# A change to a kernel

A Trainium2 kernel in raw Bass. Each change is traced through the code before it is run; then its result is given, and at the end why.

## The inputs

From the reference program:

~~~python
D_MODEL = 1024
BATCH = 1
SEQ = 512
DEPTH = 2
N_A_LAYERS = DEPTH // 2
N_B_LAYERS = DEPTH - N_A_LAYERS
SSM_GROUP = 16
SSM_GROUPS = D_MODEL // SSM_GROUP
SSM_STATE = 64
SSM_CHUNK = 128
DT_MIN = 1e-3
DT_MAX = 1e-1
HEAD_DIM = 64
N_HEADS = D_MODEL // HEAD_DIM
N_KV_HEADS = N_HEADS // 4
GQA_GROUP = N_HEADS // N_KV_HEADS
WINDOW = 128
ATTN_BLOCK = 128
ROPE_THETA = 500000.0
ROT_DIM = HEAD_DIM // 4
D_FF = 4 * D_MODEL
PLE_DIM = 256
RMS_EPS = 1e-6
NEG_INF = -1e30
RET_HEADS = 8
RET_DK = 64
RET_DV = 128
RET_CHUNK = 128
CONV_W = 1024
CONV_K = 3
MLA_HEADS = 8
MLA_NOPE = 128
MLA_ROPE = 64
MLA_DV = 128
Q_LORA = 384
KV_LORA = 256
ROPE_BASE = 10000.0
EPS = 1e-6
N_EVEN = (DEPTH + 1) // 2
N_ODD = DEPTH // 2
RET_QK = RET_HEADS * RET_DK
RET_V = RET_HEADS * RET_DV
EVEN_SPLITS = (RET_QK, RET_QK, RET_V, RET_V, CONV_W, CONV_W, CONV_W, CONV_W)
EVEN_IN = sum(EVEN_SPLITS)
EVEN_MIX = RET_V + CONV_W
MLA_QK = MLA_NOPE + MLA_ROPE
MLA_V = MLA_HEADS * MLA_DV
def setup_inputs(seed=0):
    out = dict(first_inputs(seed))
    for name, value in second_inputs(seed + 1).items():
        if name != "x":
            out[name + "_2"] = value
    return out
def setup_inputs(seed=0):
    import zlib
    import numpy as np
    out = dict(_drawn_inputs(seed))
    spreads = {}
    factors = {'norm_mix': 3.442,
     'ssm_lambda_re': 8.0,
     'kv_norm': 5.161,
     'attn_sinks': 3.323,
     'norm_ple': 8.0,
     'post_norm_2': 2.852,
     'even_conv_b_2': 8.0,
     'ret_gn_2': 5.016,
     'q_a_norm_2': 8.0,
     'kv_a_norm_2': 4.708}
    for name, (base, spread) in spreads.items():
        noise = np.random.default_rng([zlib.crc32(name.encode()), seed]).standard_normal(out[name].shape)
        drawn = base * np.exp(spread * noise) if base else spread * noise
        out[name] = __import__('jax').numpy.asarray(drawn.astype(out[name].dtype))
    for name, factor in factors.items():
        out[name] = (out[name] * factor).astype(out[name].dtype)
    return out
~~~

## The kernel

This version passes the check below. Parts that the changes do not touch are left out, as marked.

~~~python
from contextlib import ExitStack
import numpy as np
import concourse.bass as bass
from concourse import mybir
F32 = mybir.dt.float32
FR = mybir.dt.float32r
I32 = mybir.dt.int32
ALU = mybir.AluOpType
ACT = mybir.ActivationFunctionType
AX_X = mybir.AxisListType.X
P = 128
TOK = 512
D = 1024
KT = D // P
# ... lines 15 to 19 left out
GR, GH, NST = 64, 16, 64
ST = P // GH
# ... lines 22 to 27 left out
HD, NKV, GQA, WIN = 64, 4, 4, 128
NB = TOK // P
RH, RDK = 8, 64
MH, MN, MR = 8, 128, 64
QL, KL = 384, 256
RING = 4
SLOTS = 4
SLOTS1 = 6
LEAD = RING - 1
HIDDEN = ("BC", "AC")
# ... lines 38 to 46 left out
S0, SEG0, OUT0, NSTR, SEGS = {}, {}, {}, {}, {}
_s = _g = _o = 0
for _name, _n, _k in PHASES:
    S0[_name], SEG0[_name], OUT0[_name], NSTR[_name], SEGS[_name] = _s, _g, _o, _n, _k
    _s, _g, _o = _s + _n, _g + _n * _k, _o + N_OUT.get(_name, _n * _k)
NS = _s
assert NS % RING == 0
XT = {}
_x = 0
for _name, _n in [("p0", 2), ("y", 8), ("mlp0", 8), ("hid0_0", 8), ("hid0_1", 8), ("hid0_2", 8), ("hid0_3", 8), ("gate0", 8),
                  ("kvq", 16), ("o", 8), ("p1", 2), ("mlp1", 8), ("hid1_0", 8), ("hid1_1", 8), ("hid1_2", 8), ("hid1_3", 8),
                  ("gate1", 8), ("even", 8), ("conv", 8), ("ret", 8), ("odd", 8), ("lat", 5), ("oo", 8)]:
    XT[_name] = _x
# ... lines 60 to 66 stand in the diff
NCC = _c
GC = {}
_c = 0
for _name, _n in [("mix1", 8), ("kvn", 8), ("mlp0", 8), ("mlp1", 8), ("ple0", 8), ("ple1", 8), ("fin", 8), ("pre0", 8), ("pre1", 8),
                  ("post0", 8), ("post1", 8), ("gn", 8), ("qa", 3), ("kva", 2), ("cw", 24), ("cb", 8), ("sink", 16)]:
    GC[_name] = slice(_c, _c + _n)
    _c += _n
# ... lines 74 to 82 left out
        self.eng, self.sem, self.n, self.at = eng, sem, 0, None
    def now(self):
        return self.n if self.at is None else self.n + self.at[0] * self.at[1]
    def link(self, ins):
        ins.then_inc(self.sem, 1)
        self.n += 1
        self.eng.wait_ge(self.sem, self.now())
    def each(self, i, per):
        self.at, self.first = (i, per), self.n
# ... lines 92 to 94 left out
def program(nc, a):
    with ExitStack() as top:
        def sem(name):
            return top.enter_context(nc.semaphore(name))
        def area(stack, name, shape, dt=F32):
            return stack.enter_context(nc.sbuf_tensor(name, shape, dt))
        ps = top.enter_context(nc.psum_tensor("ps", [P, 8, 512], F32))
        NRM, SX, SY, SZ = 4, 5, 6, 7
        QB = (SZ, NRM)
        raw = area(top, "raw", [P, RING, D])
        cst = area(top, "cst", [P, NCC])
# ... lines 106 to 143 left out
        with ExitStack() as p0:
            X = {"P": tuple(area(p0, "P" + part, [P, 2, TOK], FR) for part in "hl")}
        h = area(main, "h", [P, KT, TOK])
        rcos = area(main, "rcos", [P, TOK])
        rsin = area(main, "rsin", [P, TOK])
        ev = area(main, "ev", [P, 2, TOK])
        sg = area(main, "sg", [P, TOK])
        sq = area(main, "sq", [P, TOK])
        acc = area(main, "acc", [P, TOK])
# ... lines 153 to 155 left out
        def pair(stack, name, tiles=KT):
            X[name] = (area(stack, name + "h", [P, tiles, TOK], FR), area(stack, name + "l", [P, tiles, TOK], FR))
        pair(main, "A")
        with ExitStack() as st:
# ... lines 160 to 163 left out
            with ExitStack() as st2:
                q1 = area(st2, "q1", [P, 8, TOK])
                k1 = area(st2, "k1", [P, 2, TOK + P])
                kv1 = area(st2, "kv1", [P, 4, TOK])
                v1 = area(st2, "v1", [P, NB, 256])
                rope1 = area(st2, "rope1", [P, 2, TOK])
# ... lines 170 to 172 left out
            with ExitStack() as st2:
                q2 = area(st2, "q2", [P, 4, TOK])
                k2 = area(st2, "k2", [P, 4, TOK])
                v2 = area(st2, "v2", [P, NB, D])
                sgr = area(st2, "sgr", [P, KT, TOK])
                cu = area(st2, "cu", [P, TOK + 2])
                cy = area(st2, "cy", [P, TOK])
# ... lines 180 to 190 stand in the diff
            qr = area(st, "qr", [P, 4, TOK])
            krz = area(st, "krz", [P, 2, TOK])
            kr = krz[:, 0, :]
# ... lines 194 to 196 left out
            with ExitStack() as st2:
# ... lines 198 to 205 left out
        evac = sem("evac")
# ... lines 207 to 212 left out
        sq_made = sem("sq_made")
        hsq_made = sem("hsq_made")
        nrm_ps = sem("nrm_ps")
# ... lines 216 to 222 stand in the diff
        dve_ch, act_ch = sem("dve_ch"), sem("act_ch")
        in_cst, in_lam, in_bc, in_x, in_d = sem("in_cst"), sem("in_lam"), sem("in_bc"), sem("in_x"), sem("in_d")
        in_h, in_p, in_pos = sem("in_h"), sem("in_p"), sem("in_pos")
        in_a1, in_rt, in_cm = sem("in_a1"), sem("in_rt"), sem("in_cm")
        fin, out_sem = sem("fin"), sem("out_sem")
        tabs, ang, sq_x, ss_x, ss_ps, std_x, u_ready = (sem(n) for n in ("tabs", "ang", "sq_x", "ss_x", "ss_ps", "std_x", "u_ready"))
# ... lines 229 to 235 left out
        sc_ps, sc_out, p_ready, pt_ps, pt_ready, o_ps, o_out = (sem(n) for n in ("sc_ps", "sc_out", "p_ready", "pt_ps", "pt_ready", "o_ps", "o_out"))
# ... lines 237 to 239 left out
        def C(name):
            return cst[:, CC[name]]
        def gain(name, m):
            return gp[:, GC[name].start + m:GC[name].start + m + 1]
# ... lines 244 to 246 left out
        PAIRS = U1 // 2
        U3 = MH * NB
        MSCALE = float(MN + MR) ** -0.5
# ... lines 250 to 287 left out
        MX, NG, SUM, RC = range(4)
# ... lines 289 to 293 left out
        def _(sp):
            sp.dma_start(lam[:, :, :], a["lam"]).then_inc(in_lam, 16)
            sp.dma_start(cst[:, :], a["cst"]).then_inc(in_cst, 16)
            sp.dma_start(gp[:, :], a["gp"]).then_inc(in_cst, 16)
            sp.dma_start(bB[:, :, :], a["bc"][:, 0:2, :]).then_inc(in_bc, 16)
            sp.dma_start(u[:, :, :], a["xch"]).then_inc(in_x, 16)
            sp.dma_start(gch[:, :], a["gch"]).then_inc(in_d, 16)
            sp.dma_start(blk[:, :], a["blk"]).then_inc(in_d, 16)
            sp.dma_start(bC[:, :, :], a["bc"][:, 2:4, :]).then_inc(in_bc, 16)
            sp.dma_start(d16[:, :, :], a["d16"]).then_inc(in_d, 16)
            for r in range(RING):
                sp.dma_start(raw[:, r, :], a["w"][r, :, :]).then_inc(raw_in[r], 16)
            def change_over(dst, src, done):
                for b in range(2):
                    sp.dma_start(dst[64 * b:64 * b + 64, :], src[64 - 64 * b:128 - 64 * b, :]).then_inc(done, 16)
            for sl in range(NSL):
                sp.wait_ge(v_sb, sl + 1)
                if sl:
                    sp.wait_ge(z_ready, sl)
                change_over(vsw, vsb, vp)
                if sl == NSL - 2:
                    sp.wait_ge(e_ready, NSL)
                    sp.dma_start(p_raw, a["p"][0, :, :, :]).then_inc(in_p, 16)
                sp.wait_ge(z_ready, sl + 1)
                if sl:
                    sp.wait_ge(s_ready, sl)
                change_over(zsw, z2, zp)
            toeplitz(sp, 1, range(ST))
            sp.wait_ge(s_ready, NSL)
            sp.dma_start(rcos[:, :].bitcast(I32), a["pos"].partition_broadcast(P)).then_inc(in_pos, 16)
            def next_strip(i, r):
                sp.wait_ge(lo_ready, RING * i + (r - RING + 1))
                sp.dma_start(raw[:, r, :], a["w"][RING * i + r, :, :]).then_inc(raw_in[r], 16)
            for r in range(RING):
                next_strip(1, r)
            sp.wait_ge(y_ps, NSL)
# ... lines 330 to 338 stand in the diff
                sp.wait_ge(fin, m + 1)
                sp.dma_start(a["out"][m, :, :], h[:, m, :]).then_inc(out_sem, 16)
            sp.wait_ge(out_sem, 16 * KT)
        @block.gpsimd
        def _(pool):
# ... lines 344 to 353 left out
                nc.gpsimd.tensor_tensor(X["P"][1][:, k, :], p_raw[:, k, :], X["P"][0][:, k, :].bitcast(F32), ALU.subtract).then_inc(x_lo, 1)
# ... lines 355 to 360 left out
        def _(act):
# ... lines 362 to 419 left out
            for sl in range(NSL):
# ... lines 421 to 432 left out
                nc.scalar.copy(vsb[:, :], ps[:, SX, :]).then_inc(v_sb, 1)
# ... lines 434 to 443 left out
            def gelu(half):
                pair, b = half // 2, half % 2
                act.wait_ge(y_ps, half + 1)
# ... lines 447 to 468 left out
            ahead("proj0", 0)
            ahead("proj0", 1)
# ... lines 471 to 477 stand in the diff
                ahead("glu", 2 * m + 1)
                o = OUT0["glu"] + 2 * m
# ... lines 480 to 482 left out
                high("A", m, h[:, m, :], gain("mlp0", m))
                answer(nc.scalar.activation(sq[:, :], h[:, m, :], ACT.Square))
            def mlp(layer):
                root(D)
                for kind, c in (("up", 0), ("up", 1), ("down", 0), ("up", 2), ("down", 1), ("up", 3), ("down", 2), ("down", 3)):
                    name = f"{kind}{layer}_{c}"
                    if kind == "up":
                        dst = X[HIDDEN[layer][c % 2]][0]
                        with act.Fori(0, 8 // RING) as i:
                            for j in range(RING):
                                ahead_loop(name, i, j)
                                act.wait_ge(evac, OUT0[name] + RING * i + j + 1)
                                nc.scalar.activation(sg[:, :], ev[:, 0, :], ACT.Square)
                                nc.scalar.activation(dst[:, RING * i + j, :], ev[:, 0, :], ACT.Square).then_inc(x_hi, 1)
# ... lines 497 to 501 left out
                    else:
                        for m in range(KT):
                            ahead(name, m)
                            act.wait_ge(evac, OUT0[name] + m + 1)
                            high("B", m, h[:, m, :], gain(f"ple{layer}", m))
                            answer(nc.scalar.activation(sq[:, :], h[:, m, :], ACT.Square))
            def gate(layer):
                ahead(f"gate{layer}", 0)
                root(D)
                for m in range(KT):
# ... lines 512 to 515 left out
                    act.wait_ge(evac, OUT0[f"gate{layer}"] + m + 1)
# ... lines 517 to 546 left out
            def exp1(pair):
                asked()
                for un in (2 * pair, 2 * pair + 1):
                    for n in range(2):
                        last = nc.scalar.activation(sm1[:, un % SLOTS1, n, :], sm1[:, un % SLOTS1, n, :], ACT.Exp, bias=stats(un, NG)[:, n:n + 1],
                                                    scale=float(HD) ** -0.5, accum_out=stats(un, SUM)[:, n:n + 1])
# ... lines 553 to 588 left out
            E0 = OUT0["even"]
# ... lines 590 to 667 left out
            def exp3(un):
                n, q0 = (un % NB + 1) * P, 8 * (un % SLOTS)
                asked()
                answer(nc.scalar.activation(sm3[:, un % SLOTS, 0:n], sm3[:, un % SLOTS, 0:n], ACT.Exp, bias=cols[:, q0 + 1:q0 + 2],
                                            scale=MSCALE, accum_out=cols[:, q0 + 2:q0 + 3]))
# ... lines 673 to 696 left out
        def _(pe):
# ... lines 698 to 704 left out
            def short_strip(name, l, per, k_tiles, x, xt, x0=0, banks=None):
                slot = (S0[name] + l) % RING
                pe.wait_ge(lo_ready, S0[name] + l + 1)
                for q in range(per):
                    o = OUT0[name] + per * l + q
                    bank = o % RING if banks is None else banks[q]
# ... lines 711 to 724 left out
                        last = nc.tensor.transpose(ps[:, 2 + half, g * P:(g + 1) * P], E[:, sl % 2, 4 * half + g, :], C("ident"))
# ... lines 726 to 748 left out
            def outputs_of(pair):
# ... lines 750 to 754 left out
                for g in range(SG):
                    half = 2 * pair + g // 4
# ... lines 757 to 772 left out
                    last = nc.tensor.transpose(ps[:, SY + t // 4, t % 4 * P:(t % 4 + 1) * P], yt[:, pair % 2, t, :, :].rearrange("p g h -> p (g h)"), C("ident"))
# ... lines 774 to 784 left out
            def strip(name, l, j, x, xt, step=1, each=None):
                slot, bank = (S0[name] + j) % RING, (OUT0[name] + j) % RING
# ... lines 787 to 795 left out
            def first_strips(name, n, x, xt, step=1, each=None):
                pe.wait_ge(lo_ready, S0[name] + n)
                pe.wait_ge(evac, OUT0[name] + n - RING)
# ... lines 799 to 806 left out
            def strip_part(name, l, part, x, bank=NRM, ahead=0):
                slot = (S0[name] + l) % RING
                if part == 0:
                    pe.wait_ge(lo_ready, S0[name] + l + 1)
                    pe.wait_ge(evac, OUT0[name] + l - ahead)
# ... lines 812 to 817 left out
                last = nc.tensor.matmul(ps[:, NRM, :], C("ones"), squares[k % 2][:, :], start=(k == 0), stop=(k == KT - 1))
# ... lines 819 to 829 left out
            def norm(src=None, bank=NRM):
                nrm[0] += 1
                pe.wait_ge(ssq_ready, nrm[0])
                nc.tensor.matmul(ps[:, bank, :], C("ones"), acc[:, :] if src is None else src, start=True, stop=True).then_inc(nrm_ps, 1)
            def mlp(layer):
                for kind, c in (("up", 0), ("up", 1), ("down", 0), ("up", 2), ("down", 1), ("up", 3), ("down", 2), ("down", 3)):
                    if kind == "up":
                        strips(f"up{layer}_{c}", MLP_IN[layer], XT[f"mlp{layer}"], between=None if c else norm)
# ... lines 838 to 845 stand in the diff
                return last
            short_strip("proj0", 1, 4, 2, "P", XT["p0"])
            strips("glu", "B", XT["y"], n=16)
            mlp(0)
            first_strips("kv", 3, "A", XT["kvq"])
# ... lines 851 to 872 stand in the diff
                if pair:
                    pe.wait_ge(sc_out, pair)
                for k in range(2):
                    n = pair % 2 * 2 + k
                    for b in range(2):
                        r = slice(64 * b, 64 * b + 64)
                        last = nc.tensor.matmul(ps[:, b, k * 256:(k + 1) * 256], q1[r, m, n * P:(n + 1) * P],
                                                k1[r, m // 4, n * P:(n + 2) * P], start=True, stop=True)
                last.then_inc(sc_ps, 1)
            def values1(pair):
# ... lines 883 to 888 left out
                for k in range(2):
                    n = pair % 2 * 2 + k
                    for kb in range(2):
                        if n + kb == 0:
                            continue
                        for b in range(2):
                            v = v1[:, n + kb - 1, m // 4 * P + 64 * b:m // 4 * P + 64 * b + 64]
                            last = nc.tensor.matmul(ps[64 * b:64 * b + 64, SX + m % 2, n * P:(n + 1) * P], v,
# ... lines 897 to 899 left out
            for half in range(2):
                for part in range(2):
                    query_half(1, half, part)
# ... lines 903 to 918 stand in the diff
                if pair:
                    pe.wait_ge(pt_ready, 2 * pair)
                for un in (2 * pair, 2 * pair + 1):
                    for k in range(4):
                        last = nc.tensor.transpose(ps[:, 2 + un % 2, k * P:(k + 1) * P], sm1[:, un % SLOTS1, k // 2, k % 2 * P:(k % 2 + 1) * P], C("ident"))
                    last.then_inc(pt_ps, 1)
# ... lines 925 to 931 left out
            def even(l):
                strip("even", l, l, "C", XT["even"])
            first_strips("even", 3, "C", XT["even"])
            nrm[0] += 1
            norm(acc2)
            nc.tensor.matmul(ps[:, SX, :], C("ones"), acc[:, :], start=True, stop=True).then_inc(nrm_ps, 1)
            for l in range(3, 8):
# ... lines 939 to 947 stand in the diff
                        pe.wait_ge(vt_done, 2 + m - 1)
                    transposes(ev[:, (m - 1) % 2, :], SZ).then_inc(vt_ps, 1)
            pe.wait_ge(evac, OUT0["even"] + 16)
            pe.wait_ge(vt_done, 2 + 7)
            transposes(ev[:, 1, :], SZ).then_inc(vt_ps, 1)
            with pe.Fori(0, 8 // RING) as i:
                for j in range(RING):
                    strip("even", 16 + RING * i + j, 16 + j, "C", XT["even"])
            pe.wait_ge(rope_done, 18)
            pe.wait_ge(vt_done, 10)
            def ret_scores(jp):
# ... lines 959 to 961 left out
                transposes(k2[:, jp, :], SX).then_inc(rk_ps, 1)
# ... lines 963 to 1001 left out
            with pe.Fori(0, 2) as i:
                for j in range(8):
                    slot, bank = (S0["eout"] + j) % RING, (OUT0["eout"] + j // 2) % RING
                    pe.wait_ge(lo_ready, S0["eout"] + j + 1 + 8 * i)
                    if j % 2 == 0:
                        pe.wait_ge(evac, OUT0["eout"] + j // 2 - RING + 1 + 4 * i)
                    x, xt = ("A", XT["conv"]) if j % 2 == 0 else ("C", XT["ret"])
                    for k in range(KT):
                        if j < 2:
                            pe.wait_ge(x_lo, xt + k + 1)
                        last = product(slot, k, bank, X[x][0][:, k, :], X[x][1][:, k, :], j % 2 == 0 and k == 0, j % 2 == 1 and k == KT - 1)
                    last.then_inc(seg_done, 1)
            norm()
            first_strips("odd", 2, "A", XT["odd"], each=add_squares)
            for l in range(2, NSTR["odd"]):
# ... lines 1017 to 1023 stand in the diff
            norm()
            for l in range(NSTR["kvb"]):
                short_strip("kvb", l, 4, 2, "L", XT["lat"], 3)
# ... lines 1027 to 1033 stand in the diff
                    pe.wait_ge(vt_done, 10 + m - 1)
                else:
                    pe.wait_ge(vt_done, 10)
                transposes(sm3[:, m % SLOTS, :], (SZ, NRM)[m % 2]).then_inc(vt_ps, 1)
            pe.wait_ge(evac, OUT0["mgate"])
            def scores3(un):
                hh, n = un // NB, un % NB
                pe.wait_ge(rope_done, 19 + hh // 2 + 1)
                if un >= 2:
                    pe.wait_ge(sc_out, PAIRS + un - 1)
                keys, qs = (n + 1) * P, slice(n * P, (n + 1) * P)
                nc.tensor.matmul(ps[:, un % 2, 0:keys], qn[:, hh, qs], kn[:, hh, 0:keys], start=True, stop=False)
                nc.tensor.matmul(ps[:, un % 2, 0:keys], qr[:, hh // 2, qs], krz[:, hh % 2, 0:keys], start=False, stop=True).then_inc(sc_ps, 1)
# ... lines 1047 to 1059 left out
            for un in range(U3):
# ... lines 1061 to 1066 left out
                transposes(sm3[:, un % SLOTS, :], 2 + un % 2, un % NB + 1).then_inc(pt_ps, 1)
# ... lines 1068 to 1073 left out
        def _(dve):
# ... lines 1075 to 1126 left out
            while m < ST:
                ab_r, ab_i = (over(pw[:, m, :], 1, m) for pw in (pwr, pwi))
                s1, s2 = (bt[:, k * 256:k * 256 + GR * m].rearrange("p (r g) -> p r g", r=m) for k in range(2))
                cmul(pwr[:, m + 1:2 * m + 1, :], pwi[:, m + 1:2 * m + 1, :], pwr[:, 1:m + 1, :], pwi[:, 1:m + 1, :], ab_r, ab_i, s1, s2)
                m *= 2
            s1, s2 = (bt[:, k * 512:k * 512 + GR * ST].rearrange("p (r g) -> p r g", r=ST) for k in range(2))
# ... lines 1133 to 1196 left out
            for sl in range(NSL):
                if sl in (NSL // 2, NSL - 1):
                    b = int(sl == NSL - 1)
                    dve.wait_ge(k_out, b + 1)
                    V.tensor_tensor(kst[0:GH, b, :, :], kst[0:GH, b, :, :], skip[:, b, :, :], ALU.add).then_inc(kst_ready, 1)
# ... lines 1202 to 1215 left out
            def bank(name, o):
                return ps[:, (OUT0[name] + o) % RING, :]
            def low(dst, m, src, g=None):
                xs[0] += 1
                dve.wait_ge(x_hi, xs[0])
                hi, lo = X[dst][0][:, m, :].bitcast(F32), X[dst][1][:, m, :]
                if g is None:
                    V.tensor_tensor(lo, src, hi, ALU.subtract).then_inc(x_lo, 1)
                else:
                    V.scalar_tensor_tensor(lo, src, g, hi, ALU.mult, ALU.subtract).then_inc(x_lo, 1)
            adds = [0]
            def start_sum():
                V.memset(acc[:, :], 0.0).then_inc(acc_add, 1)
                adds[0] += 1
            def add_square(last):
                dve.wait_ge(acc_add, adds[0])
                V.tensor_tensor(acc[:, :], acc[:, :], sq[:, :], ALU.add).then_inc(ssq_ready if last else acc_add, 1)
                adds[0] += not last
            def root(dst=rstd):
                nrm[0] += 1
                dve.wait_ge(nrm_std, nrm[0])
                ch.link(V.reciprocal(dst[:, :], std[:, :]))
# ... lines 1238 to 1244 stand in the diff
                V.tensor_tensor(dst, s1, s2, ALU.add).then_inc(rope_done, 1)
            def feature_lows(pair):
# ... lines 1247 to 1259 left out
            for m in range(4):
                out_ready("proj0", m)
                V.tensor_copy(ple[:, m, :], ps[:, (0, 1, NRM, SX)[m], :]).then_inc(evac, 1)
            feature_lows(3)
            for m in range(4, KT):
                out_ready("proj0", m)
                V.tensor_copy(ple[:, m, :], bank("proj0", m)).then_inc(evac, 1)
# ... lines 1267 to 1273 left out
            for m in range(KT + 1):
# ... lines 1275 to 1280 left out
                if m < KT:
                    answered()
                    out_ready("glu", 2 * m + 1)
                    V.tensor_tensor(ev[:, 0, :], bank("glu", 2 * m + 1), sg[:, :], ALU.mult).then_inc(evac, 2)
# ... lines 1285 to 1288 left out
            def mlp(layer):
                root()
                for kind, c in (("up", 0), ("up", 1), ("down", 0), ("up", 2), ("down", 1), ("up", 3), ("down", 2), ("down", 3)):
# ... lines 1292 to 1308 left out
                    else:
                        dve.wait_ge(evac, OUT0[name])
                        start_sum()
                        for m in range(KT):
                            out_ready(name, m)
                            V.tensor_tensor(h[:, m, :], bank(name, m), h[:, m, :], ALU.add).then_inc(evac, 1)
                            dve.wait_ge(evac, OUT0[name] + m + 1)
# ... lines 1316 to 1318 left out
            def gate(layer):
# ... lines 1320 to 1322 left out
                    ch.link(V.tensor_tensor(finpre, gp[:, GC["fin"]], gp[:, GC["pre0"]], ALU.mult))
# ... lines 1324 to 1336 left out
                for m in range(KT + 1):
# ... lines 1338 to 1341 left out
                    if m < KT:
                        answered()
                        ch.link(V.tensor_tensor(ev[:, 1, :], sg[:, :], ple[:, m, :], ALU.mult))
                        ask(V.tensor_tensor(h[:, m, :], h[:, m, :], ev[:, 1, :], ALU.add))
                        dve.wait_ge(to_act, asks[0])
            mlp(0)
            gate(0)
            for m in range(KT):
# ... lines 1350 to 1355 stand in the diff
            scaled("q", 0, q1[:, 0, :])
            dve.wait_ge(evac, OUT0["q"] + 1)
# ... lines 1358 to 1367 stand in the diff
                V.tensor_scalar(sm1[:, s0:s0 + 2, :, 256], over(gp[:, g0:g0 + 2], 2, 2), float(HD) ** 0.5, None, ALU.mult)
                dve.wait_ge(sc_ps, pair + 1)
                V.tensor_tensor(sm1[:, s0:s0 + 2, :, 0:256], ps[:, 0:2, :].rearrange("p b (n k) -> p b n k", n=2), over(msk, 1, 2), ALU.add).then_inc(sc_out, 1)
                dve.wait_ge(sc_out, pair + 1)
                ch.link(V.tensor_reduce(pair_stats(pair, MX), sm1[:, s0:s0 + 2, :, :], AX_X, ALU.max))
                ask(V.tensor_scalar(pair_stats(pair, NG), pair_stats(pair, MX), -float(HD) ** -0.5, None, ALU.mult))
# ... lines 1374 to 1383 left out
            masked_max(0)
            dve.wait_ge(evac, OUT0["q"] + 2)
            rotate_q(1)
            masked_max(1)
            for pair in range(PAIRS):
                m = (pair + 3) // 2
# ... lines 1390 to 1403 stand in the diff
            dve.wait_ge(in_p, 48)
            for k in range(2):
                low("C", k, (sq, acc)[k][:, :])
            dve.wait_ge(x_lo, xs[0])
            start_sum()
            for m in range(KT):
                out_ready("wo", m)
                V.tensor_tensor(h[:, m, :], bank("wo", m), h[:, m, :], ALU.add).then_inc(evac, 1)
                dve.wait_ge(evac, OUT0["wo"] + m + 1)
# ... lines 1413 to 1415 left out
            for o in range(8):
                out_ready("proj1", o)
                V.tensor_copy(ple[:, o, :], bank("proj1", o)).then_inc(evac, 1)
# ... lines 1419 to 1421 left out
            for m in range(KT):
                dve.wait_ge(hsq_made, m + 1)
                ch.link(V.tensor_tensor(acc[:, :], acc[:, :], hsq[:, m, :], ALU.add))
# ... lines 1425 to 1448 stand in the diff
                else:
                    dve.wait_ge(silu_done, m - 1)
                scaled("even", 16 + m, ev[:, m % 2, :])
            dve.wait_ge(silu_done, 8)
            E0 = OUT0["even"]
            dve.wait_ge(in_rt, 32)
            def by_chunk(x):
                return x.rearrange("p (n k) -> p n k", n=NB)
            def masked_scores(jp, b):
# ... lines 1458 to 1460 left out
                V.tensor_tensor(by_chunk(ev[:, 1, :]), by_chunk(ps[:, (SZ, SY)[b], :]), over(rmask[:, hh, :], 1, NB), ALU.mult).then_inc(rs_sb, 1)
# ... lines 1462 to 1481 left out
            def head_out(jp, b):
# ... lines 1483 to 1487 left out
                V.scalar_tensor_tensor(sgr[:, hh, :], std[:, :], gain("gn", hh), sgr[:, hh, :], ALU.mult, ALU.mult).then_inc(r_out, 1)
# ... lines 1489 to 1518 left out
            def post(name, buf, g, ends):
                start_sum()
                for m in range(KT):
                    out_ready(name, m, ends)
                    V.tensor_copy(buf[:, m, :], bank(name, m)).then_inc(evac, 1)
# ... lines 1524 to 1526 left out
                for m in range(KT + 1):
                    if m < KT:
                        if m >= 2 and name == "eout":
                            dve.wait_ge(to_act, asks[0] - 1)
                        elif m >= 2:
                            dve.wait_ge(fin, m - 1)
# ... lines 1533 to 1536 left out
                        else:
                            last.then_inc(fin, 1)
# ... lines 1539 to 1543 left out
            scaled("odd", 0, kr)
            start_sum()
            for m in range(5):
                scaled("odd", 1 + m, kn[:, m, :])
                answered()
                add_square(m in (2, 4))
# ... lines 1550 to 1556 stand in the diff
                        V.memset(krz[z, b, :], 0.0)
                        last = V.tensor_tensor(krz[r, b, :], ev[r, 0, :], ev[r, 1, :], ALU.add)
                    last.then_inc(rope_done, 1)
# ... lines 1560 to 1562 left out
            dve.wait_ge(rope_done, 19)
# ... lines 1564 to 1568 left out
            for l in range(NSTR["kvb"]):
                for q in range(4):
                    o = 4 * l + q
                    if o < 8:
                        scaled("kvb", o, kn[:, o, :], by=sq)
                    else:
# ... lines 1575 to 1581 stand in the diff
            dve.wait_ge(in_cm, 16)
            def masked_max3(un):
                n, q0 = (un % NB + 1) * P, 8 * (un % SLOTS)
                dve.wait_ge(sc_ps, PAIRS + un + 1)
                V.tensor_tensor(sm3[:, un % SLOTS, 0:n], ps[:, un % 2, 0:n], cm[:, TOK - n:TOK], ALU.add).then_inc(sc_out, 1)
                dve.wait_ge(sc_out, PAIRS + un + 1)
# ... lines 1588 to 1594 left out
            def gated(hh):
                dve.wait_ge(o_ps, KT + hh + 1)
                dve.wait_ge(silu_done, 8 + hh + 1)
                V.tensor_tensor(sg[:, :], ps[:, SX + hh % 2, :], sg3[:, hh, :], ALU.mult).then_inc(o_out, 1)
            masked_max3(0)
            masked_max3(1)
            for un in range(U3):
                if un + 2 < U3:
                    if un + 2 >= SLOTS:
                        dve.wait_ge(pt_ps, U1 + un + 3 - SLOTS)
# ... lines 1605 to 1614 left out
            low("C", MH - 1, sg[:, :])
            post("oout", ybuf3, "post1", 1)
            assert xs[0] == XT["oo"] + 8
        return nc
def constants():
    f = np.float32
# ... lines 1621 to 1633 stand in the diff
    cst[:, CC["nsgn"]] = -cst[:, CC["sgn"]]
    cst[:, CC["turn"]] = 2 * PI_IN * cst[:, CC["sgn"]]
    cst[:, CC["chunk"]] = np.arange(NC)[None, :]
    inv = (f(10000.0) ** (-np.arange(0, MR, 2, dtype=f) / f(MR))).astype(f)
    cst[:, CC["inv"]] = inv[np.arange(P) % 32][:, None]
    lg = np.log1p(-np.exp2(-5.0 - np.arange(RH)))
# ... lines 1640 to 1644 left out
    rmask = np.where(rel[:, None, :] >= 0, np.exp(lg[None, :, None] * np.maximum(rel, 0)[:, None, :]), 0.0) * RDK ** -0.5
    xi = np.stack([np.exp(lg[2 * j + (k >= 64)][:, None] * (k[None, :] + 1.0)) for j in range(4)], 1)
    inv1 = (f(500000.0) ** (-np.arange(0, 16, 2, dtype=f) / f(16))).astype(f)
    ang = (np.arange(TOK, dtype=f)[None, :] * inv1[:, None]).astype(f)
    rope1 = np.zeros((P, 2, TOK), f)
# ... lines 1650 to 1656 stand in the diff
    cm = np.zeros((P, TOK), f)
    cm[:, TOK - P:] = np.where(k[None, :] <= k[:, None], 0.0, NEG)
    blk = (k[:, None] // GH == k[None, :] // GH).astype(f)
    diag = np.tile(np.repeat(np.eye(GH, dtype=f), GR // 2, 1), (1, 2))
    return {"cst": cst, "rmask": rmask.astype(f), "xi": xi.astype(f), "rope1": rope1, "msk1": np.stack([first, gen, gen], 1).astype(f),
# ... lines 1662 to 1667 left out
def layouts(v):
# ... lines 1669 to 1687 left out
    kr = oi[:, QL + KL:QL + KL + MR]
# ... lines 1689 to 1731 left out
~~~

## The check

Each version is built for the chip and then run in the instruction-level simulator with its race detector on. The run must end, and the outputs must be finite and agree with the reference within bounds. A version can fail by a data race, a semaphore race, a deadlock, NaN or inf, wrong values, a read of memory that it has not written, or a refusal by the build. The simulator fills memory that was never written with NaN and refuses most reads of bytes that still belong to an earlier tile. The race detector takes semaphore waits and drains, with what follows from them, as order. Queue order serves between TensorE's matmuls and transposes, except in the row-tile case below; on another engine it does not order a compute instruction's write after an earlier compute instruction's read, whatever the distance. It also counts as data races, when nothing orders them, two engines on one PSUM bank and 32-partition quadrant, reads included; two matmuls from different row tiles of one tiling mode into one bank and quadrant; and two Pool instructions in which different Q7 cores both read or both write the same 16 partitions, the cores being counted from each operand's start partition. A wait on an engine's compute instruction covers its earlier compute instructions. Most reads of SBUF or PSUM bytes last written under another tensor's name are refused, padding included.

## Change 1, to the kernel above

~~~diff
--- before.py
+++ after.py
@@ -60,7 +60,7 @@
     _x += _n
 CC = {}
 _c = 0
-for _name, _n in [("ident", P), ("perm1", P), ("perm2", P), ("ones", P),
+for _name, _n in [("ident", P), ("perm2", P), ("ones", P), ("half", 1),
                   ("eps", 1), ("halfpi", 1), ("sgn", 1), ("nsgn", 1), ("turn", 1), ("inv", 1), ("gam", 4), ("zeta", RH), ("chunk", NC)]:
     CC[_name] = slice(_c, _c + _n)
     _c += _n
@@ -180,11 +180,14 @@
             with ExitStack() as st2:
                 ybuf = area(st2, "ybuf", [P, KT, TOK])
         with ExitStack() as st2:
-            for k in ("C",):
-                area(st2, "pad_c", [P, 2 * KT * TOK])
+            area(st2, "pad_c", [P, 2 * KT * TOK])
             area(st2, "pad_b", [P, 3 * KT * TOK + 1048])
             rmask = area(st2, "rmask", [P, RH, P])
             xi = area(st2, "xi", [P, 4, P])
+        with ExitStack() as st2:
+            area(st2, "pad_c2", [P, 2 * KT * TOK])
+            area(st2, "pad_b2", [P, 3 * KT * TOK + 1048])
+            part = area(st2, "part", [P, 2, TOK])
         with ExitStack() as st:
             qn = area(st, "qn", [P, MH, TOK])
             kn = area(st, "kn", [P, MH, TOK])
@@ -216,7 +219,9 @@
         nrm_std = sem("nrm_std")
         acc_add = sem("acc_add")
         rope_ps = sem("rope_ps")
+        part_zero = sem("part_zero")
         rope_done = sem("rope_done")
+        part_in = [sem("part_in0"), sem("part_in1")]
         vt_ps = sem("vt_ps")
         vt_done = sem("vt_done")
         silu_done = sem("silu_done")
@@ -330,9 +335,46 @@
             sp.dma_start(h[:, KT // 2:KT, :], a["xfm"][:, KT // 2:KT, :]).then_inc(in_h, 16)
             sp.wait_ge(seg_done, SEG0["glu"])
             sp.dma_start(h[:, 0:KT // 2, :], a["xfm"][:, 0:KT // 2, :]).then_inc(in_h, 16)
-            sp.dma_start(rmask[:, :, :], a["rmask"]).then_inc(in_rt, 16)
-            sp.dma_start(xi[:, :, :], a["xi"]).then_inc(in_rt, 16)
-            with sp.Fori(2, NS // RING) as i:
+            def swap(n, src, d, made):
+                sp.wait_ge(evac, made)
+                if n >= 2:
+                    sp.wait_ge(rope_done, n - 1)
+                for b in (0, 64):
+                    for lo, hi in ((b, b + d), (b + d, b)):
+                        sp.dma_start(part[lo:lo + d, n % 2, :], src[hi:hi + d, :]).then_inc(part_in[n % 2], 16)
+            def swaps_behind(t):
+                if 0 <= t - S0["kv"] < 2:
+                    j = t - S0["kv"]
+                    if j == 0:
+                        sp.wait_ge(part_zero, 1)
+                    swap(j, kv1[:, j, :], 8, OUT0["kv"] + j + 1)
+                elif 0 <= t - S0["q"] < KT:
+                    m = t - S0["q"]
+                    swap(2 + m, q1[:, m, :], 8, OUT0["q"] + m + 1)
+                elif 0 <= t - S0["even"] < KT:
+                    m = t - S0["even"]
+                    swap(10 + m, (q2 if m < 4 else k2)[:, m % 4, :], 32, OUT0["even"] + m + 1)
+                elif t == S0["even"] + KT + 3:
+                    sp.wait_ge(rope_done, 18)
+                    sp.dma_start(rmask[:, :, :], a["rmask"]).then_inc(in_rt, 16)
+                    sp.dma_start(xi[:, :, :], a["xi"]).then_inc(in_rt, 16)
+            LAG = RING + LEAD
+            def single_strips(first, last):
+                for i in range(first, last):
+                    for r in range(RING):
+                        next_strip(i, r)
+                        swaps_behind(RING * i + r - LAG)
+            Q0, Q1 = (S0["kv"] + LAG) // RING, -(-(S0["q"] + KT + LAG) // RING)
+            E0, E1 = (S0["even"] + LAG) // RING, -(-(S0["even"] + KT + 4 + LAG) // RING)
+            with sp.Fori(2, Q0) as i:
+                for r in range(RING):
+                    next_strip(i, r)
+            single_strips(Q0, Q1)
+            with sp.Fori(Q1, E0) as i:
+                for r in range(RING):
+                    next_strip(i, r)
+            single_strips(E0, E1)
+            with sp.Fori(E1, NS // RING) as i:
                 for r in range(RING):
                     next_strip(i, r)
             for m in range(KT):
@@ -471,7 +513,7 @@
             feature_highs(3)
             asked()
             ch.link(nc.scalar.activation(rcos[:, :], rsin[:, :], ACT.Abs))
-            nc.scalar.activation(rsin[:, :], rsin[:, :], ACT.Sin)
+            nc.scalar.activation(rsin[:, :], rsin[:, :], ACT.Sin, scale=C("half"))
             answer(nc.scalar.activation(rcos[:, :], rcos[:, :], ACT.Sin, bias=C("halfpi"), scale=-1.0))
             for m in range(KT):
                 ahead("glu", 2 * m)
@@ -838,8 +880,8 @@
                     else:
                         strips(f"down{layer}_{c}", HIDDEN[layer][c % 2], XT[f"hid{layer}_{c}"])
                 strips(f"gate{layer}", "B", XT[f"gate{layer}"], between=norm)
-            def partners(n, perm, src, bank):
-                nc.tensor.matmul(ps[:, bank, :], C(perm), src, start=True, stop=True).then_inc(rope_ps, 1)
+            def partners(src, bank):
+                nc.tensor.matmul(ps[:, bank, :], C("perm2"), src, start=True, stop=True).then_inc(rope_ps, 1)
             def transposes(src, bank, n=NB):
                 for k in range(n):
                     last = nc.tensor.transpose(ps[:, bank, k * P:(k + 1) * P], src[:, k * P:(k + 1) * P], C("ident"))
@@ -851,22 +893,14 @@
             norm()
             strip("kv", 3, 3, "A", XT["kvq"])
             strip("q", 0, 0, "C", XT["kvq"] + 8)
-            pe.wait_ge(evac, OUT0["q"] + 1)
-            partners(0, "perm1", kv1[:, 0, :], SX)
-            partners(1, "perm1", kv1[:, 1, :], SY)
             for j in range(2):
+                pe.wait_ge(evac, OUT0["kv"] + 2 + j + 1)
                 if j:
                     pe.wait_ge(vt_done, j)
                 transposes(kv1[:, 2 + j, :], NRM).then_inc(vt_ps, 1)
-            partners(2, "perm1", q1[:, 0, :], SZ)
             pe.wait_ge(vt_done, 2)
             def query_half(m, half, part):
-                if 2 * half + part == 0 and m >= 2:
-                    pe.wait_ge(rope_done, 3 + m - 2)
                 strip_part("q", m, 2 * half + part, "C", QB[m % 2], 1)
-            def query_partners(m):
-                pe.wait_ge(evac, OUT0["q"] + m + 1)
-                partners(2 + m, "perm1", q1[:, m, :], QB[m % 2])
             def scores1(pair):
                 m = pair // 2
                 pe.wait_ge(rope_done, 3 + m)
@@ -903,16 +937,15 @@
             scores1(0)
             for part in range(2):
                 query_half(2, 0, part)
-            query_partners(1)
             scores1(1)
             for pair in range(PAIRS):
                 m, half = 2 + (pair + 1) // 2, (pair + 1) % 2
-                if pair + 2 < PAIRS:
+                if pair % 2 == 1 and pair + 2 < PAIRS:
                     scores1(pair + 2)
                 if m < KT:
                     query_half(m, half, 0)
-                if pair % 2 == 1 and m <= KT:
-                    query_partners(m - 1)
+                if pair % 2 == 0 and pair + 2 < PAIRS:
+                    scores1(pair + 2)
                 if pair:
                     values1(pair - 1)
                 pe.wait_ge(p_ready, 2 * pair + 2)
@@ -939,9 +972,6 @@
                 even(l)
             for m in range(8):
                 even(8 + m)
-                if m >= 2:
-                    pe.wait_ge(rope_done, 10 + m - 1)
-                partners(10 + m, "perm2", (q2 if m < 4 else k2)[:, m % 4, :], SX + m % 2)
                 if m:
                     pe.wait_ge(evac, OUT0["even"] + 8 + m)
                     if m > 1:
@@ -1017,7 +1047,7 @@
                 strip("odd", l, l, "A", XT["odd"])
                 if l == 2:
                     pe.wait_ge(evac, OUT0["odd"] + 1)
-                    partners(18, "perm2", kr, SX)
+                    partners(kr, SX)
             norm()
             for l in range(NSTR["qb"]):
                 short_strip("qb", l, 2, 3, "L", XT["lat"])
@@ -1027,7 +1057,7 @@
                 pe.wait_ge(evac, OUT0["kvb"])
                 if l >= 2:
                     pe.wait_ge(rope_done, 18 + l)
-                partners(19 + l, "perm2", qr[:, l, :], SX + l % 2)
+                partners(qr[:, l, :], SX + l % 2)
             for m in range(8):
                 pe.wait_ge(evac, OUT0["kvb"] + 8 + m + 1)
                 if m >= 2:
@@ -1238,7 +1268,12 @@
             def scaled(name, o, dst, ends=1, at=None, by=None):
                 out_ready(name, o, ends)
                 V.tensor_tensor(dst, bank(name, o) if at is None else ps[:, at, :], (rstd if by is None else by)[:, :], ALU.mult).then_inc(evac, 1)
-            def rotate(n, src, dst, part_bank, cos, sin, s1, s2):
+            def rotate(n, src, dst, cos, sin, s1, s2):
+                V.tensor_tensor(s1, src, cos, ALU.mult)
+                dve.wait_ge(part_in[n % 2], 64 * (n // 2 + 1))
+                ch.link(V.tensor_tensor(s2, part[:, n % 2, :], sin, ALU.mult))
+                V.tensor_tensor(dst, s1, s2, ALU.add).then_inc(rope_done, 1)
+            def rotate_by(n, src, dst, part_bank, cos, sin, s1, s2):
                 V.tensor_tensor(s1, src, cos, ALU.mult)
                 dve.wait_ge(rope_ps, n + 1)
                 ch.link(V.tensor_tensor(s2, part_bank, sin, ALU.mult))
@@ -1350,6 +1385,7 @@
                 low("C", m, h[:, m, :], gain("mix1", m))
             root()
             dve.wait_ge(seg_done, SEG0["kv"])
+            V.memset(part[:, :, :], 0.0).then_inc(part_zero, 1)
             V.memset(k1[:, :, 0:P], 0.0)
             for o in range(4):
                 scaled("kv", o, kv1[:, o, :])
@@ -1358,10 +1394,10 @@
             dve.wait_ge(in_a1, 32)
             rc, rs = rope1[:, 0, :], rope1[:, 1, :]
             for j in range(2):
-                rotate(j, kv1[:, j, :], k1[:, j, P:], ps[:, SX + j, :], rc, rs, ev[:, 0, :], ev[:, 1, :])
+                rotate(j, kv1[:, j, :], k1[:, j, P:], rc, rs, ev[:, 0, :], ev[:, 1, :])
                 dve.wait_ge(rope_done, j + 1)
             def rotate_q(m):
-                rotate(2 + m, q1[:, m, :], q1[:, m, :], ps[:, QB[m % 2], :], rc, rs, ev[:, 0, :], ev[:, 1, :])
+                rotate(2 + m, q1[:, m, :], q1[:, m, :], rc, rs, ev[:, 0, :], ev[:, 1, :])
             def masked_max(pair):
                 s0, g0 = 2 * pair % SLOTS1, GC["sink"].start + pair // 2 * 2
                 msk = msk1[:, 0:2, :] if pair % 2 == 0 else msk1[:, 1:3, :]
@@ -1390,14 +1426,14 @@
                 if pair % 2 == 1 and m < KT:
                     scaled("q", m, q1[:, m, :], at=QB[m % 2])
                 reciprocals(pair)
+                if pair + 2 < PAIRS:
+                    if pair:
+                        dve.wait_ge(pt_ps, 2 * pair)
+                    masked_max(pair + 2)
                 if pair % 2 == 1 and m < KT:
                     dve.wait_ge(rope_done, 2 + m)
                     dve.wait_ge(evac, OUT0["q"] + m + 1)
                     rotate_q(m)
-                if pair + 2 < PAIRS:
-                    if pair:
-                        dve.wait_ge(pt_ps, 2 * pair)
-                    masked_max(pair + 2)
                 if pair % 2 == 1 and pair >= 3:
                     low("A", m - 3, ps[:, SX + (m - 3) % 2, :])
             low("A", KT - 1, ps[:, SX + (KT - 1) % 2, :])
@@ -1425,24 +1461,28 @@
             V.scalar_tensor_tensor(acc2, acc[:, :], EPS, acc2, ALU.mult, ALU.add).then_inc(ssq_ready, 2)
             root()
             nrm[0] += 1
+            def rotate_qk(m):
+                qk = (q2 if m < 4 else k2)[:, m % 4, :]
+                dve.wait_ge(evac, OUT0["even"] + m + 1)
+                if m:
+                    dve.wait_ge(rope_done, 10 + m)
+                rotate(10 + m, qk, qk, rcos[:, :], rsin[:, :], acc[:, :], cy[:, :])
             for o in range(8):
                 scaled("even", o, (q2 if o < 4 else k2)[:, o % 4, :])
-                if o == 3:
+                if o == 1:
                     dve.wait_ge(nrm_std, nrm[0])
                     ch.link(V.reciprocal(sgr[:, KT - 1, :], sq[:, :]))
-            for m in range(KT):
-                last = V.scalar_tensor_tensor(h[:, m, :], h[:, m, :], gain("fin", m), sgr[:, KT - 1, :], ALU.mult, ALU.mult)
-            ch.link(last)
+                if o >= 2:
+                    rotate_qk(o - 2)
             V.memset(cu[:, 0:2], 0.0)
             for m in range(8):
                 if m >= 2:
                     dve.wait_ge(vt_ps, 2 + m - 1)
                 scaled("even", 8 + m, ev[:, m % 2, :])
-                qk = (q2 if m < 4 else k2)[:, m % 4, :]
-                if m == 0:
-                    dve.wait_ge(evac, OUT0["even"] + 8)
-                rotate(10 + m, qk, qk, ps[:, SX + m % 2, :], rcos[:, :], rsin[:, :], acc[:, :], cy[:, :])
-                dve.wait_ge(rope_done, 10 + m + 1)
+                if m < 2:
+                    rotate_qk(6 + m)
+                last = V.scalar_tensor_tensor(h[:, m, :], h[:, m, :], gain("fin", m), sgr[:, KT - 1, :], ALU.mult, ALU.mult)
+            ch.link(last)
             for m in range(8):
                 if m < 2:
                     dve.wait_ge(vt_ps, 2 + 7 + m)
@@ -1550,7 +1590,7 @@
                 low("L", m, kn[:, m, :], gain("qa", m) if m < 3 else gain("kva", m - 3))
                 if m == 1:
                     V.tensor_tensor(ev[:, 0, :], kr[:, :], rcos[:, :], ALU.mult)
-                    dve.wait_ge(rope_ps, 19)
+                    dve.wait_ge(rope_ps, 1)
                     ch.link(V.tensor_tensor(ev[:, 1, :], ps[:, SX, :], rsin[:, :], ALU.mult))
                     for b in range(2):
                         r, z = slice(64 * b, 64 * b + 64), slice(64 - 64 * b, 128 - 64 * b)
@@ -1575,7 +1615,7 @@
                         if o >= 8 + SLOTS:
                             dve.wait_ge(vt_ps, 10 + o - 8 - SLOTS + 1)
                         scaled("kvb", o, sm3[:, o % SLOTS, :], by=sq)
-                rotate(19 + l, qr[:, l, :], qr[:, l, :], ps[:, SX + l % 2, :], rcos[:, :], rsin[:, :], ev[:, 0, :], ev[:, 1, :])
+                rotate_by(1 + l, qr[:, l, :], qr[:, l, :], ps[:, SX + l % 2, :], rcos[:, :], rsin[:, :], ev[:, 0, :], ev[:, 1, :])
                 dve.wait_ge(rope_done, 20 + l)
             dve.wait_ge(evac, OUT0["mgate"])
             dve.wait_ge(vt_ps, 18)
@@ -1621,13 +1661,12 @@
     cst = np.zeros((P, NCC), f)
     cst[:, CC["ident"]] = np.eye(P)
     cst[:, CC["ones"]] = 1.0
-    m1, m2 = (np.zeros((P, P), f) for _ in range(2))
+    m2 = np.zeros((P, P), f)
     for b in (0, 64):
-        for d in range(8):
-            m1[b + d + 8, b + d], m1[b + d, b + d + 8] = -1.0, 1.0
         for d in range(32):
-            m2[b + d + 32, b + d], m2[b + d, b + d + 32] = -1.0, 1.0
-    cst[:, CC["perm1"]], cst[:, CC["perm2"]] = m1, m2
+            m2[b + d + 32, b + d], m2[b + d, b + d + 32] = 1.0, 1.0
+    cst[:, CC["perm2"]] = m2
+    cst[:, CC["half"]] = np.where(np.arange(P) % 64 < 32, -1.0, 1.0)[:, None]
     cst[:, CC["eps"]] = EPS
     cst[:, CC["halfpi"]] = np.pi / 2
     cst[:, CC["sgn"]] = np.where(np.arange(P) < 64, 1.0, -1.0)[:, None]
@@ -1650,7 +1689,7 @@
     rope1[:, 0] = 1.0
     for b in (0, 64):
         for q in (0, 8):
-            rope1[b + q:b + q + 8, 0], rope1[b + q:b + q + 8, 1] = np.cos(ang), np.sin(ang)
+            rope1[b + q:b + q + 8, 0], rope1[b + q:b + q + 8, 1] = np.cos(ang), (1.0 if q else -1.0) * np.sin(ang)
     kj, qi = np.arange(256)[None, :], k[:, None] + P
     band = (kj <= qi) & (qi - kj < WIN)
     gen, first = np.where(band, 0.0, NEG), np.where(band & (kj >= P), 0.0, NEG)
~~~

### Trace

1. The hunks, in order.
   - Constants: `perm1` (128 columns) goes and `half` (1 column) comes.
   - Areas: `part` [P,2,512] is laid after pads equal to those before `rmask`.
   - Semaphores: `part_zero` and `part_in[0..1]`.
   - SP: `swap`, `swaps_behind`, split strip loops, and a late load of `rmask` and `xi`.
   - ACT: the sine takes `scale=C("half")`.
   - PE: `partners` loses `n` and `perm`; the kv, q and `even` partners go, with waits on `evac`/`rope_done`; `scores1` moves on even pairs.
   - DVE: `rotate` reads `part`; `rotate_by` keeps the PSUM route; `part` is zeroed; `masked_max` moves before `rotate_q`; `rotate_qk` joins the q/k trips; the `h` scaling moves.
   - The `rope_ps` counts restart at 1, and signs move into the tables.

2. Signs. The old `m2[b + d + 32, b + d] = -1.0` gave output row d as minus source row d+32, and row d+32 as plus source row d. The new matrix has both +1. `half` is -1 where p % 64 < 32, so sin(-x) puts the minus on the same rows. `rcos` is taken from Abs(`rsin`) before the in-place sine and linked, so it is unchanged. For `rope1` the table gives -sin at q=0 and +sin at q=8, matching the old `m1`. A [P,1] scale pointer is legal for ACTIVATE; the Trainium skill's ScalarE page allows per-partition scale. Values hold.

3. Are all bytes of `part` written under its own name before a read? For d=8, four DMAs write rows b..b+15 only. The rest come from `V.memset(part[:, :, :], 0.0).then_inc(part_zero, 1)`, and SP waits `part_zero` before swap 0, so the memset also precedes the DMA writes. Rows without rotation multiply 0 by a zero sine. For d=32 all 128 rows are written. No NaN arises here.

4. What shares the bytes of `part`? The pads match in size, so `part` (1024 floats a partition) lies exactly on `rmask` (8x128). The old kernel held `rmask` there from glu on, so the region is free of other tensors through attention. The new load of `rmask` waits `rope_done` 18, which is rotate 17's final add; that follows the last read of `part` and, through `part_in`, every swap. `rmask` is then written whole, and DVE waits `in_rt` 32. No growth in space. This suspicion ends at the line `sp.wait_ge(rope_done, 18)`.

5. Semaphore counts. One swap issues 2 x 2 = 4 DMAs, 64 on `part_in[n % 2]`. Rotate n=0 waits 64, n=2 waits 128, n=17 waits 64*9=576 on parity 1, its ninth swap. Can swap n+2 fill the count of swap n? Swap n first waits `rope_done` n-1, which is rotate n-2, itself past its own full `part_in` count. So only one swap is in flight per semaphore, and the buffer's last read is ordered too. The DMA page's warning about two DMAs sharing a semaphore is met, since each wait is for the full sum of its four.

6. In-place rotation. The swap DMA reads `q1[:, m, :]` after `evac` OUT0["q"]+m+1. `rotate_q` writes the same rows only in its last add, after the `part_in` wait, so the DMA read is over. `ch.link` on the second multiply covers the first. Scratch `ev` is reused after `rope_done` 2+m for later queries; for query 1, `masked_max(0)` waits `sc_ps` 1, whose matmuls waited `rope_done` 3. Ordered.

7. Strip loops. `LAG` is 7. The first kv swap stands behind load S0["kv"]+7, in trip `Q0`; the last q swap stands behind S0["q"]+14, below 4*`Q1`. The `rmask` load stands behind S0["even"]+18, below 4*`E1`. The ranges 2..Q0..Q1..E0..E1..NS//4 are contiguous, so each strip loads once.

8. Can SP block while its swap needs a later strip? At the swap for strip t, loads through t+7 are issued. That load waits `lo_ready` t+4, meaning strip t+3 is split, which with `LEAD` 3 is the ACT work at strip t. `evac` of t needs strip t and none past t+7. Rotate of even m stands after scaled m+2, again inside t+7. Even 7's swap needs even+10 split, while DVE stands at even 9. Is the q3 split placed before exp of pair 0? Rotating q0 needs it. The ACT lines around `exp1` and the body of `ahead` are left out; the printed `ahead("glu", 2 * m)` form puts the split beside its own strip. Nothing printed makes a cycle.

9. PE banks in the attention. Transposes into `NRM` now wait `evac` of kv 2 and 3, and those needed `root`, so the norm reading is over. `query_half` lost its `rope_done` wait: does query 3 overwrite an unread bank? Its part 0 waits `evac` q+3-1 = q+2, so query 1 has left `NRM`. Query 2 waits q+1, and no partner occupies `SZ` now. SX and SY lose their partner readers as well.

10. Reordered scores. At pair 0, `scores1(2)` needs `rope_done` 4 and `sc_out` 2, both before the DVE loop. At pair 1, DVE scales q2, runs `masked_max(3)` with `pt_ps` 2 and `sc_ps` 4, then rotates q2. PE's `scores1(3)` at the head of pair 1 needs `sc_out` 3, from DVE pair 0. At pair 2, `scores1(4)` needs `rope_done` 5, from DVE pair 1. At pair 12, `scores1(14)` needs `rope_done` 10, rotated at pair 11. The order of asks is unchanged, as `rotate` asks nothing. No cycle.

11. `even` on DVE. `rotate_qk(0)` writes `acc` at o=2, while PE read `acc` for the second norm. The `nrm_std` wait was moved to o=1, so that read is over. `rotate_qk` m waits `rope_done` 10+m, which guards `acc` and `cy`. `sgr[:, KT-1]` is read by the `h` scaling, ended by `ch.link(last)` before any scaled 16+m could let ACT refill `sgr`; the same link covers rotate 17's scratch. PE later waits `rope_done` 18 before the retention reads.

12. `rope_ps`: the kr product makes 1 and DVE waits 1; `rotate_by(1 + l)` waits l+2, the count after partner l. Right for l = 0 through 3.

13. The riskiest new access is the swap DMA into `part` while DVE may still read it, and `sp.wait_ge(rope_done, n - 1)` closes it. The remaining doubt is the unprinted ACT order against SP's blocked queue. Nothing found fails, so a pass is expected.

Verdict before the run: it passes the check (chance of passing: 79 in 100).

### Result

The version passed the check. It also gave the right result on a Trainium2 chip.

## Why change 1 passed

A near version deadlocked:

~~~text
DeadlockException: Deadlock detected!
simulate(): machine quiescent with 17 timeline(s) still parked — deadlock:
  Core 0: SP waits for DVE, DVE waits for PE, PE waits for ACT, ACT waits for SP.
  The program has branches, so an instruction said to be still to come may never run.
  Core 0: SP is stuck at I-405 (DMACopy, kernel.py:359): rope_done (Sem121) is 16 and must be >= 18. DVE I-12835 (TensorTensor, kernel.py:1275) would add 1, but comes 4 instructions after I-12829, where DVE is stuck; 6 more instructions would add to it.
  Core 0: DVE is stuck at I-12829 (EventSem
~~~

From that version to this one:

~~~diff
--- before.py
+++ after.py
@@ -355,8 +355,8 @@
                     m = t - S0["even"]
                     swap(10 + m, (q2 if m < 4 else k2)[:, m % 4, :], 32, OUT0["even"] + m + 1)
-                    if m == KT - 1:
-                        sp.wait_ge(rope_done, 18)
-                        sp.dma_start(rmask[:, :, :], a["rmask"]).then_inc(in_rt, 16)
-                        sp.dma_start(xi[:, :, :], a["xi"]).then_inc(in_rt, 16)
+                elif t == S0["even"] + KT + 3:
+                    sp.wait_ge(rope_done, 18)
+                    sp.dma_start(rmask[:, :, :], a["rmask"]).then_inc(in_rt, 16)
+                    sp.dma_start(xi[:, :, :], a["xi"]).then_inc(in_rt, 16)
             LAG = RING + LEAD
             def single_strips(first, last):
@@ -366,5 +366,5 @@
                         swaps_behind(RING * i + r - LAG)
             Q0, Q1 = (S0["kv"] + LAG) // RING, -(-(S0["q"] + KT + LAG) // RING)
-            E0, E1 = (S0["even"] + LAG) // RING, -(-(S0["even"] + KT + LAG) // RING)
+            E0, E1 = (S0["even"] + LAG) // RING, -(-(S0["even"] + KT + 4 + LAG) // RING)
             with sp.Fori(2, Q0) as i:
                 for r in range(RING):
@@ -1462,12 +1462,17 @@
             root()
             nrm[0] += 1
+            def rotate_qk(m):
+                qk = (q2 if m < 4 else k2)[:, m % 4, :]
+                dve.wait_ge(evac, OUT0["even"] + m + 1)
+                if m:
+                    dve.wait_ge(rope_done, 10 + m)
+                rotate(10 + m, qk, qk, rcos[:, :], rsin[:, :], acc[:, :], cy[:, :])
             for o in range(8):
                 scaled("even", o, (q2 if o < 4 else k2)[:, o % 4, :])
-                if o == 3:
+                if o == 1:
                     dve.wait_ge(nrm_std, nrm[0])
                     ch.link(V.reciprocal(sgr[:, KT - 1, :], sq[:, :]))
-            for m in range(KT):
-                last = V.scalar_tensor_tensor(h[:, m, :], h[:, m, :], gain("fin", m), sgr[:, KT - 1, :], ALU.mult, ALU.mult)
-            ch.link(last)
+                if o >= 2:
+                    rotate_qk(o - 2)
             V.memset(cu[:, 0:2], 0.0)
             for m in range(8):
@@ -1475,9 +1480,8 @@
                     dve.wait_ge(vt_ps, 2 + m - 1)
                 scaled("even", 8 + m, ev[:, m % 2, :])
-                qk = (q2 if m < 4 else k2)[:, m % 4, :]
-                if m == 0:
-                    dve.wait_ge(evac, OUT0["even"] + 8)
-                rotate(10 + m, qk, qk, rcos[:, :], rsin[:, :], acc[:, :], cy[:, :])
-                dve.wait_ge(rope_done, 10 + m + 1)
+                if m < 2:
+                    rotate_qk(6 + m)
+                last = V.scalar_tensor_tensor(h[:, m, :], h[:, m, :], gain("fin", m), sgr[:, KT - 1, :], ALU.mult, ALU.mult)
+            ch.link(last)
             for m in range(8):
                 if m < 2:
~~~

It could most easily have broken where SP, the queue that loads every strip, blocks on `rope_done`. The deciding rule is code: waits are met in queue order, so whatever completes the count must need only strips already requested.

In the near version the `rmask` load stood at `m == KT - 1`, behind even strip 7. With `LAG` 7, strips through even+14 were requested. Its `sp.wait_ge(rope_done, 18)` needs rotate 17, but there rotate 10+m followed `scaled("even", 8 + m, ...)`. Rotate 17 therefore came after output 15, whose strip SP had not yet requested. The message shows `rope_done` 16 and the cycle SP, DVE, PE, ACT, SP. Sixteen means rotates 0 to 15 were done, which is also what swap 17 asks, so that swap passed. DVE was likely parked near output 14 and ACT likely on strip 15; the printed message names neither.

In the passing version `elif t == S0["even"] + KT + 3` puts the load behind even+11, with strips through even+18 requested. `if o >= 2: rotate_qk(o - 2)` and `rotate_qk(6 + m)` put rotate 17 after output 9. The strip count inside `E1` grew by 4, which is one more trip, so that the unrolled trips reach this load. Either move alone is not run. The chip run also gave the right result.

The trace in hindsight. Step 8 decided it: loads run through t+7, the last needing strip t+3 split, and rotate of even m follows output m+2. Recounted, these hold, as do 576 for the ninth odd swap in step 5 and even+18 in step 7.

The gap is that step 8 tests the swaps but never the `rope_done` 18 wait before the `rmask` load, where the near version stopped. The numbers of steps 7 and 8 close it: rotate 17 needs output 9 and strips through even+18 are requested. Step 13 named the overwrite of `part` as riskiest instead.

Step 8 rested on the left-out ACT lines and the body of `ahead`; the pass settles that doubt for the simulator, and the chip run gave the right result.

To carry over. When a queue that loads a ring of strips also gains a semaphore wait, find the last instruction that meets the count and check that every strip it needs was requested before the wait, one-off loads included.
